# A change to a kernel

A Trainium2 kernel in raw Bass. Each change is traced through the code before it is run; then its result is given, and at the end why.

## The inputs

From the reference program:

~~~python
D_MODEL = 1024
BATCH = 1
SEQ = 128
DEPTH = 1
DEC_BATCH = 1
DEC_SEQ = 1024
PAST_LEN = 256
GRID_W = 64
A_HEADS = 4
A_HEAD_DIM = 64
A_WIDTH = A_HEADS * A_HEAD_DIM
CHUNK = 128
POOL_WINDOWS = (2, 4, 8, 16)
POOL_GROUP = 64
B_WIDTH = len(POOL_WINDOWS) * POOL_GROUP
C_HEADS = 8
QK_NOPE = 64
QK_ROPE = 32
V_DIM = 64
Q_LORA = 384
KV_LORA = 256
C_WIDTH = C_HEADS * V_DIM
MIX_WIDTH = A_WIDTH + B_WIDTH + C_WIDTH
ROPE_AXIS = QK_ROPE // 2
ROPE_THETA = 10000.0
Q_BLOCK = 128
ATTN_SCALE = (QK_NOPE + QK_ROPE) ** -0.5
OFF_U = 0
OFF_V = OFF_U + A_WIDTH
OFF_P = OFF_V + A_WIDTH
OFF_CQ = OFF_P + B_WIDTH
OFF_CKV = OFF_CQ + Q_LORA
OFF_KR = OFF_CKV + KV_LORA
PROJ_COLS = OFF_KR + QK_ROPE
N_EXPERTS = 16
EXPERT_FF = 1024
EC_CAPACITY = 2
NORM_EPS = 1e-6
kernel_name = "hybrid_diffusion_ec_mla_step"
_drawn_inputs = setup_inputs
def setup_inputs(seed: int = 0) -> dict:
    key = jax.random.key(seed)
    ks = jax.random.split(key, 26)
    f32 = jnp.float32
    def nrm(k, shape, scale):
        return jax.random.normal(k, shape, f32) * scale
    return {
        "x_prompt": nrm(ks[0], (BATCH, SEQ, D_MODEL), 1.0),
        "x_sample": nrm(ks[1], (DEC_BATCH, DEC_SEQ, D_MODEL), 1.0),
        "cache_ckv": nrm(ks[2], (DEC_BATCH, DEPTH, PAST_LEN, KV_LORA), 1.0),
        "cache_krope": nrm(ks[3], (DEC_BATCH, DEPTH, PAST_LEN, QK_ROPE), 1.0),
        "c": nrm(ks[4], (DEC_BATCH, D_MODEL), 1.0),
        "c_ctx": nrm(ks[5], (D_MODEL,), 1.0),
        "w_ada": nrm(ks[6], (DEPTH, D_MODEL, 6 * D_MODEL), 0.5 * D_MODEL ** -0.5),
        "b_ada": nrm(ks[7], (DEPTH, 6 * D_MODEL), 0.01),
        "norm1_g": 1.0 + nrm(ks[8], (DEPTH, D_MODEL), 0.05),
        "norm2_g": 1.0 + nrm(ks[9], (DEPTH, D_MODEL), 0.05),
        "w_in": nrm(ks[10], (DEPTH, D_MODEL, PROJ_COLS), D_MODEL ** -0.5),
        "w_s": nrm(ks[11], (DEPTH, A_HEADS, CHUNK, CHUNK), CHUNK ** -0.5),
        "b_s": 1.0 + nrm(ks[12], (DEPTH, A_HEADS, CHUNK), 0.1),
        "w_pool": nrm(ks[13], (DEPTH, len(POOL_WINDOWS), POOL_GROUP, POOL_GROUP), POOL_GROUP ** -0.5),
        "pool_scale": 1.0 + nrm(ks[14], (DEPTH, B_WIDTH), 0.1),
        "q_norm_g": 1.0 + nrm(ks[15], (DEPTH, Q_LORA), 0.05),
        "w_qb": nrm(ks[16], (DEPTH, Q_LORA, C_HEADS * (QK_NOPE + QK_ROPE)), Q_LORA ** -0.5),
        "kv_norm_g": 1.0 + nrm(ks[17], (DEPTH, KV_LORA), 0.05),
        "w_kvb": nrm(ks[18], (DEPTH, KV_LORA, C_HEADS * (QK_NOPE + V_DIM)), KV_LORA ** -0.5),
        "w_out": nrm(ks[19], (DEPTH, MIX_WIDTH, D_MODEL), MIX_WIDTH ** -0.5),
        "w_router": nrm(ks[20], (DEPTH, D_MODEL, N_EXPERTS), D_MODEL ** -0.5),
        "w_e1": nrm(ks[21], (DEPTH, N_EXPERTS, D_MODEL, EXPERT_FF), D_MODEL ** -0.5),
        "w_e3": nrm(ks[22], (DEPTH, N_EXPERTS, D_MODEL, EXPERT_FF), D_MODEL ** -0.5),
        "w_e2": nrm(ks[23], (DEPTH, N_EXPERTS, EXPERT_FF, D_MODEL), EXPERT_FF ** -0.5),
        "final_norm_g": 1.0 + nrm(ks[24], (D_MODEL,), 0.05),
    }
def setup_inputs(seed=0):
    import zlib
    import numpy as np
    out = dict(_drawn_inputs(seed))
    spreads = {}
    factors = {'cache_ckv': 8.0,
     'cache_krope': 8.0,
     'b_ada': 4.416,
     'norm2_g': 5.258,
     'b_s': 4.629,
     'pool_scale': 4.017,
     'q_norm_g': 8.0}
    for name, (base, spread) in spreads.items():
        noise = np.random.default_rng([zlib.crc32(name.encode()), seed]).standard_normal(out[name].shape)
        drawn = base * np.exp(spread * noise) if base else spread * noise
        out[name] = __import__('jax').numpy.asarray(drawn.astype(out[name].dtype))
    for name, factor in factors.items():
        out[name] = (out[name] * factor).astype(out[name].dtype)
    return out
~~~

## The kernel

This version passes the check below. Parts that the changes do not touch are left out, as marked.

~~~python
from contextlib import ExitStack
import numpy as np
import concourse.bass as bass
from concourse import mybir
ALU = mybir.AluOpType
ACT = mybir.ActivationFunctionType
F32 = mybir.dt.float32
U32 = mybir.dt.uint32
AX_X = mybir.AxisListType.X
P = 128
D = 1024
KD = D // P
NS, NPR = 1024, 128
T = NS + NPR
NT = T // P
GROUPS = [(0, 512), (512, 512), (1024, 128)]
GTILES = [range(0, 4), range(4, 8), range(8, 9)]
PAST = 256
KEYS = NS + PAST
ALLK = KEYS + NPR
HEADS, NOPE, ROPE, VD = 8, 64, 32, 64
QK = NOPE + ROPE
QL, KVL = 384, 256
SCALE = float(QK) ** -0.5
OFF_V, OFF_P, OFF_CQ, OFF_CKV, OFF_KR, COLS = 256, 512, 768, 1152, 1408, 1440
NE, FF = 16, 1024
CAPS, CAPP = 2 * NS // NE, 2 * NPR // NE
CAP = CAPS + CAPP
EPS = 1e-6
PAD = 8
# ... lines 31 to 36 stand in the diff
    inv = np.zeros((P, 2, FLAT), np.float32)
    for g, w in enumerate((2, 4, 8, 16)):
        left, right = w // 2, w - 1 - w // 2
        for n, at in ((NS, FLAT_AT[0]), (NPR, FLAT_AT[2])):
# ... lines 41 to 53 left out
    q_rope = np.concatenate([np.ones((NOPE, T), np.float32), cos, sin])
    k_rope = np.concatenate([sin, sin, cos, cos])
    return {
        "eye_ones": eye_ones,
# ... lines 58 to 63 stand in the diff
    jobs += [("h", g, k, "DA"[k % 2]) for g in range(3) for k in range(KD)]
    jobs += [("ada", 0, "D"), ("mod", 0, "D")]
# ... lines 66 to 79 left out
    jobs += [("pool", m, g, "A") for m in range(2) for g in range(3)]
    jobs += [("cache_c", "D"), ("cache_r", "D"), ("new", "D")]
# ... lines 82 to 88 stand in the diff
    OUT = [sum(j[-1] == JOBS[n][-1] for j in JOBS[:n + 1]) for n in range(len(JOBS))]
    ctx = ExitStack()
    with ctx:
        def sb(name, shape, dt=F32):
            return ctx.enter_context(nc.sbuf_tensor(name, shape, dt))
        def sem(name):
            return ctx.enter_context(nc.semaphore(name))
        ps = ctx.enter_context(nc.psum_tensor("ps", [P, 8, 512], F32))
        bank = [ps[:, b, :] for b in range(8)]
# ... lines 98 to 100 left out
        creg = sb("creg", [P, 2 * ALLK])
        def view(region, at, *dims):
            n = int(np.prod(dims))
            v = region[:, at:at + n]
            if len(dims) == 2:
                return v.rearrange("p (a b) -> p a b", a=dims[0])
            if len(dims) == 3:
                return v.rearrange("p (a b c) -> p a b c", a=dims[0], b=dims[1])
            return v
# ... lines 110 to 123 left out
        x_again = [view(wreg, 16384 + s * D, D) for s in range(2)]
        x2 = [view(wreg, 18432 + s * D, D) for s in range(2)]
        x2n = [view(wreg, 20480 + s * D, D) for s in range(2)]
# ... lines 127 to 135 left out
        h2T = hT
# ... lines 137 to 140 left out
        mixT = view(mreg, 0, KD, T)
# ... lines 142 to 151 left out
        b_rows = view(creg, 0, 3, 512)
        ckvT = view(creg, 0, 2, ALLK)
        aff = view(creg, 0, T)
# ... lines 155 to 163 stand in the diff
        vT = sb("vT", [P, V_ROWS])
        cond = sb("cond", [P, KD, 32])
        modT = sb("modT", [P, 2, 48])
        gain1 = sb("gain1", [P, 2, KD])
        gain2 = sb("gain2", [P, 2, KD])
        g1_rows = sb("g1_rows", [P, 2, D])
# ... lines 170 to 174 left out
        w_pool_sb = sb("w_pool_sb", [P, 2, P])
        w_r = sb("w_r", [P, KD, NE])
        rt = sb("rt", [P, 2, 512])
# ... lines 178 to 184 stand in the diff
        idx_gp = [sb(f"idx_gp{s}", [P, 1], U32) for s in range(2)]
        idx_s = sb("idx_s", [P, 1], U32)
        idx_sp = sb("idx_sp", [P, 1], U32)
        ss_x, rs_x, rx = stat[:, 0:9], stat[:, 9:18], stat[:, 18:27]
        a_max, a_neg, a_sum, a_rec = (stat[:, 28 + 4 * s:32 + 4 * s] for s in range(4))
        ss2, rs2 = stat[:, 44:46], stat[:, 46:48]
# ... lines 191 to 204 left out
        cond_ok, gain_ok = sem("cond_ok"), sem("gain_ok")
# ... lines 206 to 212 left out
        w_out_in = sem("w_out_in")
        wq_in, wkv_in, wq_ok = sem("wq_in"), sem("wkv_in"), sem("wq_ok")
        proj_mm, q_out, k_out, v_out = sem("proj_mm"), sem("q_out"), sem("k_out"), sem("v_out")
        s_mm, max_ok, neg_ok, exp_ok, rec_ok, norm_ok = (sem(s) for s in (
            "s_mm", "max_ok", "neg_ok", "exp_ok", "rec_ok", "norm_ok"))
        t_mm, t_out, pv_mm, pv_out = (sem(s) for s in ("t_mm", "t_out", "pv_mm", "pv_out"))
        xa_in = [sem(f"xa_in{s}") for s in range(2)]
        x2_st = [sem(f"x2_st{s}") for s in range(2)]
# ... lines 221 to 229 stand in the diff
        idx_ok, sidx_ok = sem("idx_ok"), sem("sidx_ok")
        rows_in = [sem(f"rows_in{s}") for s in range(2)]
        rows_p_in = [sem(f"rows_p_in{s}") for s in range(2)]
        h_mm, silu_ok, hid_ok, y_mm, y_out, tr_mm, tr_out = (sem(s) for s in (
# ... lines 234 to 240 left out
        def evicted(eng, n):
            eng.wait_ge(out_d if JOBS[n][-1] == "D" else out_a, OUT[n])
# ... lines 243 to 249 left out
        def _(sp):
            sp.dma_start(const[:], eye_ones).then_inc(const_in, 16)
# ... lines 252 to 266 left out
            for r in range(3):
                for g in range(4):
                    at = r * 2048 + g * 512
# ... lines 270 to 299 left out
            def head_weights(i):
                sp.dma_start(wq_raw, w_qb[0, :, i * 2 * QK:(i + 1) * 2 * QK].rearrange(
                    "(k p) f -> p k f", p=P)).then_inc(wq_in, 16)
                for k in range(2):
                    for part in range(2):
                        src = w_kvb[0, k * P:(k + 1) * P, i * 2 * P:(i + 1) * 2 * P]
                        src = src.rearrange("p (j c e) -> p j c e", j=2, c=2)[:, :, part, :]
                        sp.dma_start(wkv[:, k, part, :].rearrange("p (j e) -> p j e", j=2), src).then_inc(wkv_in, 16)
            head_weights(0)
            computed(sp, NUM[("pool", 1, 2)])
            sp.dma_start(w_out_sb, w_out[0].rearrange("(k p) f -> p k f", p=P)).then_inc(w_out_in, 16)
            for t in range(2):
                sp.dma_start(x_again[t], tok_rows(x_sample, x_prompt, t)).then_inc(xa_in[t], 16)
            evicted(sp, NUM[("new",)])
            sp.dma_start(new_ckv[0, 0], new_out[:, 0:KVL]).then_inc(new_st, 16)
            sp.dma_start(new_krope[0, 0], new_out[:, KVL:KVL + ROPE]).then_inc(new_st, 16)
            for i in range(1, 4):
# ... lines 317 to 322 stand in the diff
                sp.dma_start(w1[s], w_e1[0, 0, :, s * 512:(s + 1) * 512].rearrange(
                    "(k p) f -> p k f", p=P)).then_inc(w1_in[s], 16)
            for t in range(NT):
                s = t % 2
                sp.wait_ge(x2_ok, t + 1)
                sp.dma_start(x2_dram[t * P:(t + 1) * P, :], x2[s]).then_inc(x2_st[s], 16)
                if t + 2 < NT:
                    sp.dma_start(x_again[s], tok_rows(x_sample, x_prompt, t + 2)).then_inc(xa_in[s], 16)
                sp.wait_ge(x2n_ok, t + 1)
                sp.dma_start(xn_dram[t * P:(t + 1) * P, :], x2n[s]).then_inc(xn_st[s], 16)
            sp.wait_ge(o_mm, 2 * NT)
# ... lines 334 to 336 left out
            for s in range(2):
                sp.wait_ge(x2_st[s], 16 * (5 - s))
                sp.wait_ge(xn_st[s], 16 * (5 - s))
            sp.wait_ge(h2_mm, 2 * NT)
# ... lines 341 to 347 stand in the diff
                    sp.wait_ge(h_mm, e * 16 + 8 * s + 8)
                    sp.dma_start(w1[s], w_e1[0, bass.ds(e + 1, 1), :, s * 512:(s + 1) * 512].rearrange(
                        "e (k p) f -> p (e k) f", p=P)).then_inc(w1_in[s], 16)
                    sp.dma_start(w3[s], w_e3[0, bass.ds(e + 1, 1), :, s * 512:(s + 1) * 512].rearrange(
# ... lines 352 to 365 left out
        def _(pe):
            def project(n, w_at, m, g):
                g0, gn = GROUPS[g]
# ... lines 369 to 537 left out
            def attend(i, fill):
# ... lines 539 to 547 left out
                def weigh(t, half):
# ... lines 549 to 556 left out
                    for kt in tiles:
                        for j in range(2):
                            src = kt if t < NT - 1 else 0
# ... lines 560 to 586 left out
                    fill(n - 14)
# ... lines 588 to 608 stand in the diff
            with pe.Fori(0, 3) as i:
                attend(i, lambda x: queries(i + 1, x))
                keys_values(i + 1)
            attend(3, lambda x: out_proj(x) if x < 4 else None)
            def h2_turn(t):
# ... lines 614 to 662 stand in the diff
                    pe.wait_ge(rows_p_in[b], half * 16 + 16)
                if not (first and k < 2):
                    pe.wait_ge(tr_out, q - 1)
                o = bank[6 + k % 2]
                pe.transpose(o[:, 0:CAPS], x_rows[b][:, k * P:(k + 1) * P], ident)
                pe.transpose(o[:, CAPS:CAP], x_rows_p[b][0:CAPP, k * P:(k + 1) * P],
                             ident[0:CAPP, 0:CAPP]).then_inc(tr_mm, 1)
            def back(e, k, q):
                if k == 0:
                    pe.wait_ge(y_out, e * 8 + 8)
                pe.wait_ge(tr_out, q - 1)
                o = bank[6 + k % 2]
                pe.transpose(o[:, 0:P], yT[:, k, 0:CAPS], ident)
                pe.transpose(o[0:CAPP, P:2 * P], yT[:, k, CAPS:CAP], ident).then_inc(tr_mm, 1)
            def expert(half, b, first=False, final=False):
                e = half * 2 + b
                for f in range(8):
# ... lines 680 to 683 left out
                    for w, o, freed in ((w1, bank[f % 2], silu_ok), (w3, bank[2 + f % 2], hid_ok)):
                        if not (first and f < 2):
                            pe.wait_ge(freed, e * 8 + f - 1)
                        for k in range(KD):
                            if f == 0 and w is w1 and k in (0, KD - 1):
                                pe.wait_ge(tr_out, e * 16 + (8 if first else 0) - (k == 0))
# ... lines 690 to 694 left out
                for dm in range(8):
                    if not (first and dm < 2):
                        pe.wait_ge(y_out, e * 8 + dm - 1)
                    for f in range(8):
# ... lines 699 to 702 left out
                        mm = pe.matmul(bank[4 + dm % 2][:, 0:CAP], w2[f // 4][:, f % 4, dm * P:(dm + 1) * P],
                                       hidT[:, f, :], start=(f == 0), stop=(f == 7))
# ... lines 705 to 711 stand in the diff
            with pe.Fori(0, NE // 2 - 1) as i2:
# ... lines 713 to 718 left out
        def _(act):
# ... lines 720 to 730 left out
            act.activation(rs_x, rs_x, ACT.Sqrt).then_inc(sqrt_ok, 1)
            squares = 0
            for n, job in enumerate(JOBS):
                kind = job[0]
                o = bank[n % 8]
                if kind in ("ckv", "cq"):
                    g0, gn = GROUPS[job[2]]
                    src = ckvT if kind == "ckv" else cqT
                    at = g0 if job[2] < 2 or kind == "cq" else KEYS
# ... lines 740 to 775 left out
                elif kind == "pool":
                    g0, gn = GROUPS[job[2]]
                    a = act.activation(mixT[:, 2 + job[1], g0:g0 + gn], o[:, 0:gn], ACT.Copy,
                                       scale=vT[:, V_PS + job[1]:V_PS + job[1] + 1])
# ... lines 780 to 786 left out
            def attend(i):
                def turned(n, ch):
# ... lines 789 to 791 left out
                    act.activation(probT[:, 2 * (t % 2) + j, ch * 512:ch * 512 + w], bank[6][:, 0:w],
                                   ACT.Copy).then_inc(t_out, 1)
                for n in range(18):
# ... lines 795 to 803 left out
                    src = ps[:, s:s + 3, :].rearrange("p b f -> p (b f)")[:, 0:w]
                    act.activation(prob[n % 2][:, 0:w], src, ACT.Exp, bias=a_neg[:, n % 4:n % 4 + 1], scale=SCALE,
                                   accum_out=a_sum[:, n % 4:n % 4 + 1]).then_inc(exp_ok, 1)
# ... lines 807 to 811 left out
            with act.Fori(0, 3) as i:
                attend(i)
# ... lines 814 to 839 stand in the diff
                    if not (first and f < 2):
                        act.wait_ge(hid_ok, e * 8 + f - 1)
                    act.activation(silu_h[:, f % 2, :], bank[f % 2][:, 0:CAP], ACT.Silu).then_inc(silu_ok, 1)
                for dm in range(8):
                    act.wait_ge(y_mm, e * 8 + dm + 1)
                    for cnd, (a, z) in enumerate(((0, CAPS), (CAPS, CAP))):
                        ins = act.activation(yT[:, dm, a:z], bank[4 + dm % 2][:, a:z], ACT.Copy,
                                             scale=modT[:, cnd, 40 + dm:41 + dm])
                    ins.then_inc(y_out, 1)
# ... lines 849 to 851 left out
            for t in range(NT + 1):
                if t < NT:
# ... lines 854 to 856 left out
                    act.activation(fin_squares[t % 2], x_fin[t], ACT.Square, accum_out=ss_x[:, t:t + 1]).then_inc(fss_ok, 1)
                if t > 0:
                    act.wait_ge(fvar_ok, t)
                    act.activation(rs_x[:, t - 1:t], rs_x[:, t - 1:t], ACT.Sqrt).then_inc(fsqrt_ok, 1)
        @block.vector
        def _(dve):
# ... lines 863 to 870 left out
            def fold_wq(i):
                dve.wait_ge(wq_in, i * 16 + 16)
                for k in range(3):
# ... lines 874 to 876 left out
                    src = raw[:, :, NOPE:QK].rearrange("p j (b s e) -> p j b s e", b=2, s=2)
# ... lines 878 to 1018 left out
            def highest(i, n):
# ... lines 1020 to 1022 left out
                src = ps[:, s:s + 3, :].rearrange("p b f -> p (b f)")[:, 0:w]
# ... lines 1024 to 1032 left out
            def attend(i, more):
                def weighed(t):
                    dve.wait_ge(pv_mm, i * NT + t + 1)
                    dve.tensor_copy(mreg[:, bass.ds(i * T + 4 * T + t * P, P)], bank[7][:, 0:P]).then_inc(pv_out, 1)
                for n in range(18):
# ... lines 1038 to 1043 left out
                    dve.wait_ge(exp_ok, i * 18 + n + 1)
                    dve.reciprocal(a_rec[:, r:r + 1], a_sum[:, r:r + 1]).then_inc(rec_ok, 1)
                    dve.wait_ge(rec_ok, i * 18 + n + 1)
                    dve.tensor_scalar(prob[n % 2][:, 0:w], prob[n % 2][:, 0:w], a_rec[:, r:r + 1], None,
                                      ALU.mult).then_inc(norm_ok, 1)
# ... lines 1049 to 1057 left out
            keys_values(0)
            with dve.Fori(0, 3) as i:
# ... lines 1060 to 1136 stand in the diff
                    ins = dve.tensor_scalar(xsT[b][:, k, a:z], bank[6 + k % 2][:, a:z], gain2[:, cnd, k:k + 1],
                                            modT[:, cnd, 24 + k:25 + k], ALU.mult, ALU.add)
                ins.then_inc(tr_out, 1)
            def back(e, b, k, q, first=False):
                if k == 0 and not first:
                    dve.wait_ge(added, (e - 1) * 16)
                    dve.wait_ge(added_p, (e - 1) * 16)
# ... lines 1144 to 1152 stand in the diff
                    dve.wait_ge(h_mm, e * 16 + 2 * f + 2)
                    dve.tensor_tensor(hidT[:, f, :], bank[2 + f % 2][:, 0:CAP], silu_h[:, f % 2, :],
                                      ALU.mult).then_inc(hid_ok, 1)
# ... lines 1156 to 1172 left out
            for t in range(NT + 1):
# ... lines 1174 to 1177 left out
                if t > 0:
# ... lines 1179 to 1181 left out
                    dve.scalar_tensor_tensor(out=x_fin[t - 1], in0=x_fin[t - 1], scalar=rx[:, t - 1:t], in1=final_row,
                                             op0=ALU.mult, op1=ALU.mult).then_inc(fin_ok, 1)
        @block.gpsimd
        def _(pool):
            steps = [0]
            def then(ins):
                steps[0] += 1
                ins.then_inc(pool_step, 1)
# ... lines 1190 to 1193 left out
            for m in range(2):
# ... lines 1195 to 1201 left out
                if m == 1:
                    then(pool.tensor_tensor(a[:, 4:FLAT - 4], b[:, 2:FLAT - 6], b[:, 6:FLAT - 2], ALU.add))
                    then(pool.tensor_tensor(b[64:, 8:FLAT - 8], a[64:, 4:FLAT - 12], a[64:, 12:FLAT - 4], ALU.add))
                then(pool.tensor_tensor(a[0:64, :], a[0:64, :], inv_sb[0:64, m, :], ALU.mult))
                then(pool.tensor_tensor(a[64:, :], b[64:, :], inv_sb[64:, m, :], ALU.mult))
# ... lines 1207 to 1212 stand in the diff
                pool.tensor_copy(idx_g[b][:], pick_s[:, e:e + 1])
                pool.tensor_copy(idx_gp[b][0:CAPP, :], pick_p[0:CAPP, e:e + 1]).then_inc(idx_ok, 1)
# ... lines 1215 to 1221 left out
            def scatter(e, b, ready):
                pool.tensor_copy(idx_s[:], pick_s[:, e:e + 1])
                pool.tensor_copy(idx_sp[0:CAPP, :], pick_p[0:CAPP, e:e + 1]).then_inc(sidx_ok, 1)
                pool.wait_ge(sidx_ok, e + 1)
                pool.wait_ge(tr_out, ready)
                pool.indirect_dma_start(out=x2_dram, out_offset=bass.IndirectOffsetOnAxis(ap=idx_s[:], axis=0),
                                        in_=y_rows[b], in_offset=None, compute_op=ALU.add).then_inc(added, 16)
                pool.indirect_dma_start(out=x2_dram,
                                        out_offset=bass.IndirectOffsetOnAxis(ap=idx_sp[0:CAPP, :], axis=0),
                                        in_=y_rows_p[b][0:CAPP, :], in_offset=None,
# ... lines 1232 to 1238 stand in the diff
            gather(0, 0, later=False)
            gather(1, 1, later=False)
# ... lines 1241 to 1243 left out
                scatter(e, e % 2, min(e * 16 + 24, NE * 16))
Q_BANK = (1, 2, 4, 5, 0, 3)
# ... lines 1246 to 1257 stand in the diff
        'w_e1', 'w_e3', 'w_e2', 'final_norm_g']
_OUTS = [(1, NPR, D), (1, NS, D), (1, 1, NPR, KVL), (1, 1, NPR, ROPE)]
# ... lines 1260 to 1273 left out
~~~

## The check

Each version is built for the chip and then run in the instruction-level simulator with its race detector on. The run must end, and the outputs must be finite and agree with the reference within bounds. A version can fail by a data race, a semaphore race, a deadlock, NaN or inf, wrong values, a read of memory that it has not written, or a refusal by the build. The simulator fills memory that was never written with NaN and refuses most reads of bytes that still belong to an earlier tile.

## Change 1, to the kernel above

~~~diff
--- before.py
+++ after.py
@@ -31,6 +31,8 @@
 FLAT = NS + NPR + 4 * PAD
 FLAT_AT = [PAD, PAD + 512, NS + 3 * PAD]
 RING = 6
+R_TILES = (range(0, 5), range(5, 8), range(8, 9))
+PICKED = T + 1124
 V_N1, V_N2, V_C, V_PS, V_QN, V_KN, V_ROWS = 0, 8, 16, 32, 34, 37, 39
 def tables():
     eye_ones = np.concatenate([np.eye(P), np.ones((P, P))], 1).astype(np.float32)
@@ -58,6 +60,7 @@
         "inv_count": inv.reshape(P, 2 * FLAT),
         "q_rope": q_rope,
         "k_rope": k_rope,
+        "flip": np.ascontiguousarray(np.eye(P, dtype=np.float32)[::-1]),
     }
 def plan_jobs():
     jobs = [("vecs", "D"), ("w_s", "D")]
@@ -82,7 +85,7 @@
     return jobs
 def build(nc, x_prompt, x_sample, cache_ckv, cache_krope, c, c_ctx, w_ada, b_ada, norm1_g, norm2_g,
           w_in, w_s, b_s, w_pool, pool_scale, q_norm_g, w_qb, kv_norm_g, w_kvb, w_out, w_router,
-          w_e1, w_e3, w_e2, final_norm_g, eye_ones, inv_count, q_rope, k_rope,
+          w_e1, w_e3, w_e2, final_norm_g, eye_ones, inv_count, q_rope, k_rope, flip,
           y_prompt, y_sample, new_ckv, new_krope):
     JOBS = plan_jobs()
     NUM = {j[:-1]: n for n, j in enumerate(JOBS)}
@@ -155,9 +158,15 @@
         logit = view(creg, T, NT, NE)
         prob_e = view(creg, T + 144, NT, NE)
         r_stat = view(creg, T + 288, 4, NT)
-        top_val = view(creg, T + 324, CAP)
-        top_idx_f = view(creg, T + 468, CAP)
-        picked = view(creg, T + 612, 4, NE)
+        merge_mask = view(creg, T, CAPS)
+        merge_diff = view(creg, T + 144, CAPS)
+        list_val = view(creg, T + 324, 2 * CAPS)
+        list_idx_f = view(creg, T + 580, 2 * CAPS)
+        top_val = view(creg, T + 836, CAP)
+        top_idx_f = view(creg, T + 980, CAP)
+        picked = view(creg, PICKED, 4, NE)
+        list_turned = view(creg, PICKED + 64, 2 * NE)
+        flip_sb = view(creg, PICKED + 96, P)
         const = sb("const", [P, 2 * P])
         ident, ones = const[:, 0:P], const[:, P:2 * P]
         vecs = sb("vecs", [P, P])
@@ -178,7 +187,7 @@
         mod_rows = rt[:, 0, :]
         w_rot = sb("w_rot", [P, KD, ROPE])
         stat = sb("stat", [P, 48])
-        top_idx = sb("top_idx", [NE, CAP], U32)
+        list_idx = sb("list_idx", [NE, CAPS + CAP], U32)
         pick_s = sb("pick_s", [P, NE], U32)
         pick_p = sb("pick_p", [P, NE], U32)
         idx_g = [sb(f"idx_g{s}", [P, 1], U32) for s in range(2)]
@@ -221,9 +230,11 @@
         xn_st = [sem(f"xn_st{s}") for s in range(2)]
         o_mm, o_out, x2_ok, ss2_ok, var2_ok, sqrt2_ok, rec2_ok, x2n_ok = (sem(s) for s in (
             "o_mm", "o_out", "x2_ok", "ss2_ok", "var2_ok", "sqrt2_ok", "rec2_ok", "x2n_ok"))
-        h2_mm, h2_out_a, h2_out_d, lg_mm, lg_out = (sem(s) for s in (
-            "h2_mm", "h2_out_a", "h2_out_d", "lg_mm", "lg_out"))
-        r_mm, r_step, r_exp = sem("r_mm"), sem("r_step"), sem("r_exp")
+        h2_mm, h2_out, lg_mm, lg_out = (sem(s) for s in ("h2_mm", "h2_out", "lg_mm", "lg_out"))
+        tok_mm, shift_ok, r_exp, prob_ok, back_mm, aff_out = (sem(s) for s in (
+            "tok_mm", "shift_ok", "r_exp", "prob_ok", "back_mm", "aff_out"))
+        flip_in, list_ok, flip_mm, turned_ok, merged, picks_mm, picks_ok, r_step = (sem(s) for s in (
+            "flip_in", "list_ok", "flip_mm", "turned_ok", "merged", "picks_mm", "picks_ok", "r_step"))
         w1_in = [sem(f"w1_in{s}") for s in range(2)]
         w3_in = [sem(f"w3_in{s}") for s in range(2)]
         w2_in = [sem(f"w2_in{s}") for s in range(2)]
@@ -317,6 +328,8 @@
                 sp.wait_ge(wq_ok, i)
                 sp.wait_ge(proj_mm, i * 12)
                 head_weights(i)
+            sp.wait_ge(proj_mm, 48)
+            sp.dma_start(flip_sb, flip).then_inc(flip_in, 16)
             sp.wait_ge(pv_mm, 4 * NT)
             sp.wait_ge(new_st, 32)
             for s in range(2):
@@ -341,7 +354,7 @@
             for s in range(2):
                 sp.dma_start(w2[s], w_e2[0, 0, s * 512:(s + 1) * 512, :].rearrange(
                     "(k p) f -> p k f", p=P)).then_inc(w2_in[s], 16)
-            sp.wait_ge(lg_mm, 3)
+            sp.wait_ge(lg_mm, NT)
             sp.dma_start(final_row, final_norm_g.rearrange("(a d) -> a d", a=1).to_broadcast([P, D])).then_inc(frow_in, 16)
             with sp.Fori(0, NE - 1) as e:
                 for s in range(2):
@@ -588,21 +601,25 @@
                 weigh(8, 0)
                 fill(4)
                 fill(5)
-            def out_proj(x):
+            def out_proj(x, ks=range(KD)):
                 t, hf = divmod(x, 2)
-                if x == 0:
-                    pe.wait_ge(w_out_in, 16)
-                    evicted(pe, NUM[("pool", 1, 2)])
-                if hf == 0:
-                    pe.wait_ge(pv_out, 3 * NT + t + 1)
-                if x >= 4:
-                    pe.wait_ge(o_out, x - 3)
-                elif x >= 2:
-                    pe.wait_ge(exp_ok, 69 + x)
-                for k in range(KD):
-                    mm = pe.matmul(bank[O_BANK[x % 4]], mixT[:, k, t * P:(t + 1) * P],
+                if ks[0] == 0:
+                    if x == 0:
+                        pe.wait_ge(w_out_in, 16)
+                        evicted(pe, NUM[("pool", 1, 2)])
+                    if hf == 0:
+                        pe.wait_ge(pv_out, 3 * NT + t + 1)
+                    if x >= 6:
+                        pe.wait_ge(o_out, x - 1)
+                    elif x >= 4:
+                        pe.wait_ge(o_out, x - 3)
+                    elif x >= 2:
+                        pe.wait_ge(exp_ok, 69 + x)
+                for k in ks:
+                    mm = pe.matmul(bank[o_bank(x)], mixT[:, k, t * P:(t + 1) * P],
                                    w_out_sb[:, k, hf * 512:(hf + 1) * 512], start=(k == 0), stop=(k == KD - 1))
-                mm.then_inc(o_mm, 1)
+                if k == KD - 1:
+                    mm.then_inc(o_mm, 1)
             for x in range(6):
                 queries(0, x)
             keys_values(0)
@@ -614,49 +631,84 @@
                 pe.wait_ge(x2n_ok, t + 1)
                 for hf in range(2):
                     if t >= 1:
-                        pe.wait_ge(h2_out_d if hf else h2_out_a, t)
+                        pe.wait_ge(h2_out, 2 * t - 1 + hf)
                     for a in range(4):
                         kk = 4 * hf + a
                         mm = pe.transpose(bank[4 + hf][:, a * P:(a + 1) * P], x2n[t % 2][:, kk * P:(kk + 1) * P], ident)
                     mm.then_inc(h2_mm, 1)
-            def logits(g):
-                g0, gn = GROUPS[g]
-                pe.wait_ge(h2_out_a, GTILES[g][-1] + 1)
-                pe.wait_ge(h2_out_d, GTILES[g][-1] + 1)
-                if g:
-                    pe.wait_ge(lg_out, g)
-                else:
+            def logits(t):
+                pe.wait_ge(h2_out, 2 * t + 2)
+                if t == 0:
                     pe.wait_ge(w_r_in, 16)
                     pe.wait_ge(t_out, 4 * 50)
+                if t >= 4:
+                    pe.wait_ge(lg_out, t - 3)
                 for k in range(KD):
-                    mm = pe.matmul(bank[6][0:NE, 0:gn], w_r[:, k, :], h2T[:, k, g0:g0 + gn],
-                                   start=(k == 0), stop=(k == KD - 1))
+                    mm = pe.matmul(bank[6][0:NE, (t % 4) * P:(t % 4 + 1) * P], w_r[:, k, :],
+                                   h2T[:, k, t * P:(t + 1) * P], start=(k == 0), stop=(k == KD - 1))
                 mm.then_inc(lg_mm, 1)
-            for t in range(2, NT):
+            def by_token(g):
+                pe.wait_ge(lg_out, R_TILES[g][-1] + 1)
+                for t in R_TILES[g]:
+                    mm = pe.transpose(bank[7][:, t * NE:(t + 1) * NE], aff[0:NE, t * P:(t + 1) * P], ident[0:NE, 0:NE])
+                mm.then_inc(tok_mm, 1)
+            def by_expert(g):
+                pe.wait_ge(prob_ok, g + 1)
+                if g:
+                    pe.wait_ge(aff_out, 1)
+                for a, t in enumerate(R_TILES[g]):
+                    o = bank[3] if g == 2 or a == 4 else bank[0]
+                    mm = pe.transpose(o[0:NE, (a % 4) * P:(a % 4 + 1) * P], prob_e[:, t, :], ident)
+                mm.then_inc(back_mm, 1)
+            for t in range(2, 8):
                 out_proj(2 * t)
                 if t == 3:
                     h2_turn(1)
-                out_proj(2 * t + 1)
-                h2_turn(0 if t == 2 else t - 1)
-                if t == 5:
-                    logits(0)
-            h2_turn(NT - 1)
-            logits(1)
-            logits(2)
-            pe.wait_ge(lg_out, 3)
-            for t in range(NT):
-                mm = pe.transpose(bank[7][:, t * NE:(t + 1) * NE], aff[0:NE, t * P:(t + 1) * P], ident[0:NE, 0:NE])
-            mm.then_inc(r_mm, 1)
-            pe.wait_ge(r_step, R_PROB)
-            for t in range(NT):
-                mm = pe.transpose(bank[t // 4][0:NE, (t % 4) * P:(t % 4 + 1) * P], prob_e[:, t, :], ident)
-            mm.then_inc(r_mm, 1)
-            pe.wait_ge(r_step, R_TOP)
+                if t >= 3:
+                    logits(t - 2 if t > 3 else 0)
+                if t == 3:
+                    out_proj(7)
+                    h2_turn(2)
+                    logits(1)
+                elif t == 6:
+                    out_proj(13, range(0, 4))
+                    by_token(0)
+                    out_proj(13, range(4, KD))
+                    h2_turn(5)
+                else:
+                    out_proj(2 * t + 1)
+                    h2_turn(0 if t == 2 else t - 1)
+                if t == 6:
+                    by_expert(0)
+            out_proj(16)
+            logits(6)
+            h2_turn(7)
+            out_proj(17, range(0, 4))
+            logits(7)
+            out_proj(17, range(4, 5))
+            by_token(1)
+            out_proj(17, range(5, KD))
+            by_expert(1)
+            h2_turn(8)
+            logits(8)
+            by_token(2)
+            by_expert(2)
+            pe.wait_ge(list_ok, 1)
+            for a, x in enumerate((list_val, list_idx_f)):
+                mm = pe.transpose(bank[3][:, P + a * NE:P + (a + 1) * NE], x[0:NE, 0:CAPS], ident[0:NE, 0:NE])
+            mm.then_inc(flip_mm, 1)
+            pe.wait_ge(flip_in, 16)
+            pe.wait_ge(turned_ok, 1)
+            for a in range(2):
+                mm = pe.matmul(bank[3][0:NE, (2 + a) * P:(3 + a) * P], list_turned[:, a * NE:(a + 1) * NE], flip_sb,
+                               start=True, stop=True)
+            mm.then_inc(flip_mm, 1)
+            pe.wait_ge(merged, 1)
             pe.transpose(bank[4][:, 0:NE], top_val[0:NE, 0:CAPS], ident[0:NE, 0:NE])
             pe.transpose(bank[4][:, NE:2 * NE], top_idx_f[0:NE, 0:CAPS], ident[0:NE, 0:NE])
             pe.transpose(bank[4][0:CAPP, 2 * NE:3 * NE], top_val[0:NE, CAPS:CAP], ident[0:NE, 0:NE])
             pe.transpose(bank[4][0:CAPP, 3 * NE:4 * NE], top_idx_f[0:NE, CAPS:CAP],
-                         ident[0:NE, 0:NE]).then_inc(r_mm, 1)
+                         ident[0:NE, 0:NE]).then_inc(picks_mm, 1)
             def gathered(half, b, k, q, first=False):
                 if k == 0:
                     pe.wait_ge(rows_in[b], half * 16 + 16)
@@ -705,7 +757,7 @@
                     mm.then_inc(y_mm, 1)
                     if not final:
                         gathered(half + b, 1 - b, dm, e * 16 + 8 + dm)
-            pe.wait_ge(r_step, R_PICK)
+            pe.wait_ge(picks_ok, 1)
             for k in range(KD):
                 gathered(0, 0, k, k, first=True)
             expert(0, 0, first=True)
@@ -814,26 +866,42 @@
                 keys_out(i + 1)
             attend(3)
             def h2_evict(t):
-                act.wait_ge(h2_mm, 2 * t + 1)
                 cnd = t // 8
-                for a in range(4):
-                    ins = act.activation(h2T[:, a, t * P:(t + 1) * P], bank[4][:, a * P:(a + 1) * P], ACT.Identity,
-                                         bias=modT[:, cnd, 24 + a:25 + a], scale=gain2[:, cnd, a:a + 1])
-                ins.then_inc(h2_out_a, 1)
+                for hf in range(2):
+                    act.wait_ge(h2_mm, 2 * t + 1 + hf)
+                    for a in range(4):
+                        kk = 4 * hf + a
+                        ins = act.activation(h2T[:, kk, t * P:(t + 1) * P], bank[4 + hf][:, a * P:(a + 1) * P],
+                                             ACT.Identity, bias=modT[:, cnd, 24 + kk:25 + kk],
+                                             scale=gain2[:, cnd, kk:kk + 1])
+                    ins.then_inc(h2_out, 1)
+            def router_exp(g):
+                a, z = R_TILES[g][0], R_TILES[g][-1] + 1
+                act.wait_ge(shift_ok, g + 1)
+                act.activation(prob_e[:, a:z, :], logit[:, a:z, :], ACT.Exp).then_inc(r_exp, 1)
             act.wait_ge(gain_ok, 2)
             for t in range(NT):
+                s = t % 2
+                if t == 6:
+                    router_exp(0)
+                if t == 3:
+                    h2_evict(0)
+                    h2_evict(1)
+                elif t > 3:
+                    h2_evict(t - 1)
+                if t == 8:
+                    router_exp(1)
                 act.wait_ge(x2_ok, t + 1)
                 if t >= 2:
-                    act.wait_ge(xn_st[t % 2], 16 * (t // 2))
+                    act.wait_ge(xn_st[s], 16 * (t // 2))
                     act.wait_ge(h2_mm, 2 * (t - 1))
-                act.activation(x2n[t % 2], x2[t % 2], ACT.Square, accum_out=ss2[:, t % 2:t % 2 + 1]).then_inc(ss2_ok, 1)
+                act.activation(x2n[s], x2[s], ACT.Square, accum_out=ss2[:, s:s + 1]).then_inc(ss2_ok, 1)
                 act.wait_ge(var2_ok, t + 1)
-                act.activation(rs2[:, t % 2:t % 2 + 1], ss2[:, t % 2:t % 2 + 1], ACT.Sqrt).then_inc(sqrt2_ok, 1)
-                if t >= 1:
-                    h2_evict(t - 1)
-            h2_evict(NT - 1)
-            act.wait_ge(r_step, R_SHIFT)
-            act.activation(prob_e, logit, ACT.Exp).then_inc(r_exp, 1)
+                act.activation(rs2[:, s:s + 1], ss2[:, s:s + 1], ACT.Sqrt).then_inc(sqrt2_ok, 1)
+                act.wait_ge(rec2_ok, t + 1)
+                act.activation(x2n[s], x2[s], ACT.Copy, scale=rs2[:, s:s + 1]).then_inc(x2n_ok, 1)
+            h2_evict(8)
+            router_exp(2)
             def expert(e, first=False):
                 for f in range(8):
                     act.wait_ge(h_mm, e * 16 + 2 * f + 1)
@@ -1060,77 +1128,132 @@
                 attend(i, True)
                 keys_values(i + 1)
             attend(3, False)
-            def h2_evict(t):
-                dve.wait_ge(h2_mm, 2 * t + 2)
-                cnd = t // 8
-                for a in range(4):
-                    kk = 4 + a
-                    ins = dve.tensor_scalar(h2T[:, kk, t * P:(t + 1) * P], bank[5][:, a * P:(a + 1) * P],
-                                            gain2[:, cnd, kk:kk + 1], modT[:, cnd, 24 + kk:25 + kk], ALU.mult, ALU.add)
-                ins.then_inc(h2_out_d, 1)
-            def logits_out(g):
-                g0, gn = GROUPS[g]
-                dve.wait_ge(lg_mm, g + 1)
-                dve.tensor_copy(aff[0:NE, g0:g0 + gn], bank[6][0:NE, 0:gn]).then_inc(lg_out, 1)
-            dve.wait_ge(gain_ok, 2)
-            for t in range(NT):
-                s, cnd = t % 2, t // 8
-                if t >= 2:
+            def o_evict(x):
+                t, hf = divmod(x, 2)
+                s = t % 2
+                if hf == 0 and t >= 2:
                     dve.wait_ge(x2_st[s], 16 * (t // 2))
-                    dve.wait_ge(ss2_ok, t - 1)
-                for hf in range(2):
-                    x = 2 * t + hf
-                    dve.wait_ge(o_mm, x + 1)
-                    dve.tensor_tensor(x2[s][:, hf * 512:(hf + 1) * 512], bank[O_BANK[x % 4]],
-                                      g1_rows[:, cnd, hf * 512:(hf + 1) * 512], ALU.mult).then_inc(o_out, 1)
-                dve.wait_ge(o_out, 2 * t + 2)
-                dve.wait_ge(xa_in[s], 16 * (t // 2 + 1))
-                dve.tensor_tensor(x2[s], x2[s], x_again[s], ALU.add).then_inc(x2_ok, 1)
+                    dve.wait_ge(x2n_ok, t - 1)
+                dve.wait_ge(o_mm, x + 1)
+                dve.tensor_tensor(x2[s][:, hf * 512:(hf + 1) * 512], bank[o_bank(x)],
+                                  g1_rows[:, t // 8, hf * 512:(hf + 1) * 512], ALU.mult).then_inc(o_out, 1)
+            def norm2(t):
+                s = t % 2
                 dve.wait_ge(ss2_ok, t + 1)
                 dve.tensor_scalar(ss2[:, s:s + 1], ss2[:, s:s + 1], 1.0 / D, EPS, ALU.mult, ALU.add).then_inc(var2_ok, 1)
                 dve.wait_ge(sqrt2_ok, t + 1)
                 dve.reciprocal(rs2[:, s:s + 1], rs2[:, s:s + 1]).then_inc(rec2_ok, 1)
-                dve.wait_ge(rec2_ok, t + 1)
-                dve.tensor_scalar(x2n[s], x2[s], rs2[:, s:s + 1], None, ALU.mult).then_inc(x2n_ok, 1)
-                if t >= 1:
-                    h2_evict(t - 1)
-                if t == 5:
-                    logits_out(0)
-            h2_evict(NT - 1)
-            logits_out(1)
-            logits_out(2)
+            def logits_out(t):
+                dve.wait_ge(lg_mm, t + 1)
+                dve.tensor_copy(aff[0:NE, t * P:(t + 1) * P], bank[6][0:NE, (t % 4) * P:(t % 4 + 1) * P]).then_inc(lg_out, 1)
             done = [0]
             def routed(ins):
                 done[0] += 1
                 ins.then_inc(r_step, 1)
                 dve.wait_ge(r_step, done[0])
-            dve.wait_ge(r_mm, 1)
-            routed(dve.tensor_copy(logit.rearrange("p t e -> p (t e)"), bank[7][:, 0:NT * NE]))
-            routed(dve.tensor_reduce(r_stat[:, 0, :], logit, AX_X, ALU.max))
-            routed(dve.tensor_tensor(logit, logit, r_stat[:, 0, :].unsqueeze(2).to_broadcast([P, NT, NE]), ALU.subtract))
-            assert done[0] == R_SHIFT
-            dve.wait_ge(r_exp, 1)
-            routed(dve.tensor_reduce(r_stat[:, 1, :], prob_e, AX_X, ALU.add))
-            routed(dve.reciprocal(r_stat[:, 2, :], r_stat[:, 1, :]))
-            routed(dve.tensor_tensor(prob_e, prob_e, r_stat[:, 2, :].unsqueeze(2).to_broadcast([P, NT, NE]), ALU.mult))
-            assert done[0] == R_PROB
-            dve.wait_ge(r_mm, 2)
-            routed(dve.tensor_copy(aff[0:NE, :], ps[0:NE, 0:3, :].rearrange("p b f -> p (b f)")[:, 0:T]))
-            for cnd, (a, z, at, cap) in enumerate(((0, NS, 0, CAPS), (NS, T, CAPS, CAPP))):
-                for r in range(cap // 8):
-                    v = top_val[0:NE, at + 8 * r:at + 8 * r + 8]
+            def shifted(g):
+                a, z = R_TILES[g][0], R_TILES[g][-1] + 1
+                dve.wait_ge(tok_mm, g + 1)
+                routed(dve.tensor_copy(logit[:, a:z, :].rearrange("p t e -> p (t e)"), bank[7][:, a * NE:z * NE]))
+                routed(dve.tensor_reduce(r_stat[:, 0, a:z], logit[:, a:z, :], AX_X, ALU.max))
+                dve.tensor_tensor(logit[:, a:z, :], logit[:, a:z, :],
+                                  r_stat[:, 0, a:z].unsqueeze(2).to_broadcast([P, z - a, NE]),
+                                  ALU.subtract).then_inc(shift_ok, 1)
+            def normalised(g):
+                a, z = R_TILES[g][0], R_TILES[g][-1] + 1
+                dve.wait_ge(r_exp, g + 1)
+                routed(dve.tensor_reduce(r_stat[:, 1, a:z], prob_e[:, a:z, :], AX_X, ALU.add))
+                routed(dve.reciprocal(r_stat[:, 2, a:z], r_stat[:, 1, a:z]))
+                dve.tensor_tensor(prob_e[:, a:z, :], prob_e[:, a:z, :],
+                                  r_stat[:, 2, a:z].unsqueeze(2).to_broadcast([P, z - a, NE]),
+                                  ALU.mult).then_inc(prob_ok, 1)
+            def probs_out(g):
+                a = R_TILES[g][0] * P
+                n = len(R_TILES[g]) * P
+                dve.wait_ge(back_mm, g + 1)
+                first = bank[3] if g == 2 else bank[0]
+                ins = dve.tensor_copy(aff[0:NE, a:a + min(n, 512)], first[0:NE, 0:min(n, 512)])
+                if n > 512:
+                    ins = dve.tensor_copy(aff[0:NE, a + 512:a + n], bank[3][0:NE, 0:n - 512])
+                ins.then_inc(aff_out, 1)
+                dve.wait_ge(aff_out, g + 1)
+            def pick(g, rounds):
+                a, z = R_TILES[g][0] * P, (R_TILES[g][-1] + 1) * P
+                vals = top_val[0:NE, CAPS:CAP] if g == 2 else list_val[0:NE, g * CAPS:(g + 1) * CAPS]
+                cap = CAPP if g == 2 else CAPS
+                for r in rounds:
+                    v = vals[:, 8 * r:8 * r + 8]
+                    at = g * CAPS + 8 * r
                     routed(dve.max(v, aff[0:NE, a:z]))
-                    dve.max_index(top_idx[:, at + 8 * r:at + 8 * r + 8], v, aff[0:NE, a:z])
-                    routed(dve.match_replace(aff[0:NE, a:z], v, aff[0:NE, a:z], -1.0))
-            routed(dve.tensor_copy(top_idx_f[0:NE, :], top_idx[:]))
-            routed(dve.tensor_scalar(top_idx_f[0:NE, CAPS:CAP], top_idx_f[0:NE, CAPS:CAP], float(NS), None, ALU.add))
-            assert done[0] == R_TOP
-            dve.wait_ge(r_mm, 3)
+                    ins = dve.max_index(list_idx[:, at:at + 8], v, aff[0:NE, a:z])
+                    if r < cap // 8 - 1:
+                        ins = dve.match_replace(aff[0:NE, a:z], v, aff[0:NE, a:z], -1.0)
+                    routed(ins)
+            dve.wait_ge(gain_ok, 2)
+            for t in range(6):
+                o_evict(2 * t)
+                if t >= 3:
+                    logits_out(t - 2 if t > 3 else 0)
+                o_evict(2 * t + 1)
+                if t == 3:
+                    logits_out(1)
+                norm2(t)
+            o_evict(12)
+            logits_out(4)
+            shifted(0)
+            normalised(0)
+            o_evict(13)
+            norm2(6)
+            probs_out(0)
+            pick(0, range(0, 2))
+            o_evict(14)
+            logits_out(5)
+            pick(0, range(2, 6))
+            o_evict(15)
+            pick(0, range(6, 7))
+            norm2(7)
+            pick(0, range(7, 8))
+            o_evict(16)
+            logits_out(6)
+            pick(0, range(8, 10))
+            logits_out(7)
+            shifted(1)
+            normalised(1)
+            o_evict(17)
+            probs_out(1)
+            pick(0, range(10, 11))
+            norm2(8)
+            pick(0, range(11, 13))
+            logits_out(8)
+            shifted(2)
+            pick(0, range(13, 14))
+            normalised(2)
+            pick(0, range(14, 16))
+            dve.tensor_copy(list_idx_f[0:NE, 0:CAPS], list_idx[:, 0:CAPS]).then_inc(list_ok, 1)
+            probs_out(2)
+            pick(1, range(0, 8))
+            dve.wait_ge(flip_mm, 1)
+            dve.tensor_copy(list_turned, bank[3][:, P:P + 2 * NE]).then_inc(turned_ok, 1)
+            pick(2, range(0, 2))
+            pick(1, range(8, 16))
+            for out, src, base in ((list_idx_f[0:NE, CAPS:2 * CAPS], list_idx[:, CAPS:2 * CAPS], R_TILES[1][0] * P),
+                                   (top_idx_f[0:NE, CAPS:CAP], list_idx[:, 2 * CAPS:CAPS + CAP], NS)):
+                routed(dve.tensor_copy(out, src))
+                routed(dve.tensor_scalar(out, out, float(base), None, ALU.add))
+            dve.wait_ge(flip_mm, 2)
+            first_v, first_i = bank[3][0:NE, 2 * P:3 * P], bank[3][0:NE, 3 * P:4 * P]
+            last_v, last_i = list_val[0:NE, CAPS:2 * CAPS], list_idx_f[0:NE, CAPS:2 * CAPS]
+            mask, diff = merge_mask[0:NE, :], merge_diff[0:NE, :]
+            dve.tensor_tensor(mask, first_v, last_v, ALU.is_ge)
+            dve.tensor_tensor(top_val[0:NE, 0:CAPS], first_v, last_v, ALU.max)
+            routed(dve.tensor_tensor(diff, first_i, last_i, ALU.subtract))
+            routed(dve.tensor_tensor(diff, diff, mask, ALU.mult))
+            dve.tensor_tensor(top_idx_f[0:NE, 0:CAPS], diff, last_i, ALU.add).then_inc(merged, 1)
+            dve.wait_ge(picks_mm, 1)
             dve.tensor_copy(picked[:, 0, :], bank[4][:, 0:NE])
             dve.tensor_copy(picked[0:CAPP, 2, :], bank[4][0:CAPP, 2 * NE:3 * NE])
             dve.tensor_copy(pick_s[:], bank[4][:, NE:2 * NE])
-            routed(dve.tensor_copy(pick_p[0:CAPP, :], bank[4][0:CAPP, 3 * NE:4 * NE]))
-            assert done[0] == R_PICK
+            dve.tensor_copy(pick_p[0:CAPP, :], bank[4][0:CAPP, 3 * NE:4 * NE]).then_inc(picks_ok, 1)
             def gathered(b, k, q):
                 dve.wait_ge(tr_mm, q + 1)
                 for cnd, (a, z) in enumerate(((0, CAPS), (CAPS, CAP))):
@@ -1144,9 +1267,9 @@
                 dve.wait_ge(tr_mm, q + 1)
                 o = bank[6 + k % 2]
                 dve.tensor_scalar(y_rows[b][:, k * P:(k + 1) * P], o[:, 0:P],
-                                  creg[:, bass.ds(T + 612 + e, 1)], None, ALU.mult)
+                                  creg[:, bass.ds(PICKED + e, 1)], None, ALU.mult)
                 dve.tensor_scalar(y_rows_p[b][0:CAPP, k * P:(k + 1) * P], o[0:CAPP, P:2 * P],
-                                  creg[0:CAPP, bass.ds(T + 612 + 2 * NE + e, 1)], None, ALU.mult).then_inc(tr_out, 1)
+                                  creg[0:CAPP, bass.ds(PICKED + 2 * NE + e, 1)], None, ALU.mult).then_inc(tr_out, 1)
             def expert(e, b, first=False, unscattered=False, final=False):
                 for f in range(8):
                     dve.wait_ge(silu_ok, e * 8 + f + 1)
@@ -1207,6 +1330,10 @@
                 pool.tensor_tensor(a, a, p, ALU.subtract).then_inc(diff_ok, 1)
             computed(pool, NUM[("kr", 2)])
             pool.memset(cache_r, 0.0).then_inc(crope_zero, 1)
+            for t in range(NT):
+                pool.wait_ge(o_out, 2 * t + 2)
+                pool.wait_ge(xa_in[t % 2], 16 * (t // 2 + 1))
+                pool.tensor_tensor(x2[t % 2], x2[t % 2], x_again[t % 2], ALU.add).then_inc(x2_ok, 1)
             def gather(e, b, later=True):
                 if later:
                     pool.wait_ge(h_mm, (e - 2) * 16 + 1)
@@ -1232,7 +1359,7 @@
                                         compute_op=ALU.add).then_inc(added_p, 16)
                 pool.wait_ge(added, (e + 1) * 16)
                 pool.wait_ge(added_p, (e + 1) * 16)
-            pool.wait_ge(r_step, R_PICK)
+            pool.wait_ge(picks_ok, 1)
             for s in range(2):
                 pool.wait_ge(xn_st[s], 16 * (5 - s))
                 pool.wait_ge(x2_st[s], 16 * (5 - s))
@@ -1246,12 +1373,10 @@
 K_GROUPS = ((0, 512), (512, 512), (1024, 384))
 V_BANK, V_TILES = (5, 3, 4), (4, 4, 3)
 CHUNK_TILES = (4, 4, 2)
-O_BANK = (1, 2, 0, 3)
+def o_bank(x):
+    return (1, 2, 0, 3)[x] if x < 4 else 1 + x % 2
 def turns_before(n, ch):
     return 3 * n + ch if n < 16 else 32 + n
-R_SHIFT, R_PROB = 3, 6
-R_TOP = R_PROB + 1 + 2 * (CAP // 8) + 2
-R_PICK = R_TOP + 1
 LAST_SQ = {2 * g + 1: ("sskv", g) for g in range(3)} | {6 + 3 * g + 2: ("ssq", g) for g in range(3)}
 _INS = ['x_prompt', 'x_sample', 'cache_ckv', 'cache_krope', 'c', 'c_ctx', 'w_ada', 'b_ada', 'norm1_g', 'norm2_g',
         'w_in', 'w_s', 'b_s', 'w_pool', 'pool_scale', 'q_norm_g', 'w_qb', 'kv_norm_g', 'w_kvb', 'w_out', 'w_router',
~~~

### Trace

1. Hunks in order.
 - Constants: `R_TILES` (tiles 0-4, 5-7, 8) and `PICKED = T + 1124`; table `flip`, a reversed identity, and a new argument `flip`.
 - creg views: `merge_mask`, `merge_diff`, `list_val`, `list_idx_f`, `top_val`, `top_idx_f`, `picked`, `list_turned`, `flip_sb`. `top_idx` becomes `list_idx [16, 272]` U32.
 - Semaphores: `h2_out` replaces two; `r_mm` is split; `r_step` becomes DVE-only.
 - sp: loads `flip_sb` after `proj_mm >= 48`; `final_row` waits `lg_mm >= NT`.
 - PE: `out_proj` banks, per-tile logits, `by_token`, `by_expert`, flip matmuls.
 - ACT: all h2 evictions, the x2n scaling, `router_exp` per group.
 - DVE: `o_evict`, per-group router, top-k over lists, a merge.
 - Pool: residual add `x2 += x_again`. Gather and scatter wait on `picks_ok`.

2. creg layout, with T = 1152 and CAPS = 128, CAP = 144. `logit` T..T+144, `prob_e` T+144..288, `r_stat` T+288..324, `list_val` T+324..580, `list_idx_f` T+580..836, `top_val` T+836..980, `top_idx_f` T+980..1124, `picked` T+1124..1188, `list_turned` T+1188..1220, `flip_sb` T+1220..1348. The end is 2500, below 2*ALLK = 2816. `merge_mask` T..T+128 lies on logit; `merge_diff` T+144..272 lies on prob_e. Both are written after `flip_mm >= 2`, after every softmax, so logit and prob_e are dead (PE's `by_expert(2)` precedes the flips on its queue).

3. Does the early `flip_sb` DMA land on live bytes? It covers creg 2372..2500, inside `ckvT` (2 x 1408, k=1 columns 964..1092). The last ckvT readers are key and value projections on PE, counted by `proj_mm`; head_weights(i) waits `i*12`, so 48 stands for four rounds of 12. Queries use 6 and keys_values the rest, and the same count lets wkv be overwritten, so 48 is the last keys_values(3). The third Fori trip runs `queries(3)` and `keys_values(3)`, giving 48 in total. Other early writers into creg: `aff`, `logit` come later, after `lg_mm`, whose PE matmuls wait on `t_out 200`. The skipped lines could hold another reader (cq and others), yet none is printed. Closed as far as printed. That semaphore is waited for by SP before `pv_mm`, in SP's order; no cycle, since proj_mm precedes attend(3).

4. `out_proj` banks. x 0..3: banks 1,2,0,3; x>=4: 1 + x%2, so even on bank 1, odd on bank 2. x=4 bank 1 needs x=0 evicted: `o_out >= 1`. x=5 bank 2 needs x=1: `o_out >= 2`. x=6 bank 1 needs x=4: `o_out >= 5`; x=7: 6. Right. Calls 13 and 17 in pieces: the waits run only with `ks[0]==0`, and the increment only at k == 7. Bank 2 accumulates alone between pieces; the interposed transposes go to bank 7. Bank 0 and 3: x=2 (bank 0) evicted by o_out 3, x=3 (bank 3) by o_out 4, long before `by_expert(0)`.

5. h2 turn. Banks 4 and 5. `h2_turn(t)` hf=0 waits `h2_out >= 2t-1`, hf=1 `2t`: eviction of (t-1, hf) is number 2(t-1)+hf+1 = 2t-1+hf. Right. PE order: t=2: h2_turn(0); t=3: out 6, h2_turn(1), logits(0), out 7, h2_turn(2), logits(1); t=4: out 8, logits(2), out 9, h2_turn(3); t=5: logits(3), h2_turn(4); t=6: out 12, logits(4), 13a, by_token(0), 13b, h2_turn(5), by_expert(0); t=7: out 14, logits(5), out 15, h2_turn(6). Then out 16, logits(6), h2_turn(7), and so on. by_token(0) needs lg_out 5, tiles 0..4 done. Right.

6. ACT order: t=0,1,2 norms; t=3: evict 0, evict 1, norm 3; t=4: evict 3! At t=4 the call is `h2_evict(t - 1)` = 3. At t=3 it evicts 0 and 1 only.7. Is tile 2 evicted elsewhere? The loop gives t=3: tiles 0, 1; t=4: 3; t=5: 4; t=6: 5; t=7: 6; t=8: 7; after the loop `h2_evict(8)`. The printed ACT loop is whole, and no other engine increments `h2_out`: DVE's own `h2_evict` was removed. Tile 2 has no eviction; eight calls give 16 increments in total against 18 wanted.

8. Following it by count. After ACT's t=3 evictions `h2_out` is 4. ACT then runs norm 3: `x2_ok >= 4`, `xn_st[1] >= 16`, `h2_mm >= 4`, all reachable. At t=4 ACT first calls `h2_evict(3)`, whose wait is `act.wait_ge(h2_mm, 2 * t + 1 + hf)` = 7. PE at that time has turned tiles 0, 1, 2: `h2_mm` = 6 (turn 2 needed `h2_out >= 3` and 4, met, and `x2n_ok >= 3`, met). PE does logits(1) with `h2_out >= 4`, then t=4: out_proj(8), waiting `o_out >= 7`, which DVE gives. Then logits(2): `pe.wait_ge(h2_out, 2 * t + 2)` = 6. `h2_out` is 4.

9. Can anything free either? PE cannot reach `h2_turn(3)`, the only further source of `h2_mm`, because it sits at logits(2) in its own in-order stream. ACT, the only source of `h2_out`, sits on `h2_mm >= 7`. DVE at t=4 after o_evict(8) waits in `logits_out(2)` for `lg_mm >= 3`; it holds 2. Pool waits for `o_out >= 10`; SP for `x2_ok >= 5`. All five engines are parked, and no DMA in flight raises these semaphores.

10. Is there a fault met earlier? The Pool add: `x2[s]` written by DVE, `o_out >= 2t+2` and `xa_in` precede it, and both operands are SBUF, legal for GpSimd. The next DVE write of slot s waits `x2_st` and `x2n_ok >= t-1`, i.e. ACT's last read of the old tile. `ss2`/`rs2`: ss2_ok, var2_ok, sqrt2_ok, rec2_ok chain each access.

11. Bank 6 needs a look: logits(0) fills columns 0-127 and logits(1) columns 128-255, and only t>=4 waits `lg_out`. DVE's `logits_out(0)` reads bank 6, partitions 0-15, while PE's logits(1) might write the same bank and quadrant. No wait orders those two. The Trainium skill's PSUM page says two engines on one bank and quadrant at once collide even at disjoint columns. In between PE has out_proj(7) (eight 512-column matmuls) and the tile 2 transposes, while the copy is of 128 columns, and DVE must only finish o_evict(6) first, so an overlap in time is unlikely, though not excluded. It is a possible fault, not a certain one.

12. The later parts, briefly. Merge: the first list is reversed by `flip`, so max(first[127-i], last[i]) pairs a descending with an ascending list, which selects the top 128; index bases are 640 and 1024. `list_idx` regions 0, 128, 256 match `g * CAPS`. These are never reached.

13. Ranking: the wait cycle ACT (`h2_mm >= 7`) against PE (`h2_out >= 6`) arises on every schedule, from the skipped tile 2. The bank 6 overlap depends on timing. The forecast is a deadlock around tile 2 of the second norm.

Verdict before the run: it deadlocks (chance of passing: 3 in 100).

### Result

The version failed with a data race.

~~~text
PsumBankConflict: PSUM bank conflict (core 0): PE WRITE(ps) and the earlier DVE READ(ps) both use PSUM bank 6, partitions 0-31, and nothing orders them: the earlier instruction is DVE instruction #535 and engine PE is only synchronized with DVE instructions through #533.
Prior Instruction I-5840 : DVE TensorCopy wait:S[lg_mm]>=1 out=[dt.float32@creg_set:[[2816, 16], [1, 128]]] in=[dt.float32@ps_set+3072:[[4096, 16], [1, 128]]]  update:S[lg_out]++1
Current Instruction I-2550 :  PE Matmult wait:S[h2_out]>=4 out=[dt.float32@ps_set+3200:[[4096, 16], [1, 128]]] in=[dt.float32@hreg_set+128:[[9216, 128], [1, 128]], dt.float32@w_r_set:[[128, 128], [1, 16]]] start_tensor_calc=True stop_tensor_calc=False tile_size=(128, 32) tile_position=(0, 0) 
~~~

## Trying a fix

Step 11 found it: `logits(1)` writes bank 6 while the DVE read at +3072, `logits_out(0)` (#535), is unordered; PE knows DVE only through #533. The flip transposes repeat this on bank 3 against `probs_out(2)`. Steps 6 to 9 give tile 2's missing eviction.

~~~diff
--- before.py
+++ after.py
@@ -642,6 +642,6 @@
                     pe.wait_ge(w_r_in, 16)
                     pe.wait_ge(t_out, 4 * 50)
-                if t >= 4:
-                    pe.wait_ge(lg_out, t - 3)
+                if t >= 1:
+                    pe.wait_ge(lg_out, t)
                 for k in range(KD):
                     mm = pe.matmul(bank[6][0:NE, (t % 4) * P:(t % 4 + 1) * P], w_r[:, k, :],
@@ -695,4 +695,5 @@
             by_expert(2)
             pe.wait_ge(list_ok, 1)
+            pe.wait_ge(aff_out, 3)
             for a, x in enumerate((list_val, list_idx_f)):
                 mm = pe.transpose(bank[3][:, P + a * NE:P + (a + 1) * NE], x[0:NE, 0:CAPS], ident[0:NE, 0:NE])
@@ -888,4 +889,5 @@
                     h2_evict(0)
                     h2_evict(1)
+                    h2_evict(2)
                 elif t > 3:
                     h2_evict(t - 1)
~~~

Each `logits(t)` now follows the copy of tile t - 1, and `aff_out >= 3` puts the flip transposes after `probs_out(2)`. `h2_evict(2)` brings `h2_out` to 18. PE turns tile 2 before needing ACT's norm 3, and DVE reaches each logits copy without later PE work, so no printed cycle appears. The remaining risk is the early `flip_sb` load over `ckvT`, where a left-out reader could race, and the untested merge. Chance of passing: 81 in 100.

The patched version passed the check.

The run confirms that the three hunks together pass (not run on a chip). It tests no hunk alone, so neither the need for the bank 3 wait nor the tile 2 hang is shown by a run; both rest on reading the code. The patch cures the race by real ordering. It gives up letting `logits(t)` run beside the copy of tile t - 1, so the four column slots of bank 6 no longer serve a purpose.

## Why change 1 failed

The bank and the quadrant decide, not the columns: the message names both, and the Trainium skill's PSUM page says that different engines must be kept apart by bank × quadrant. Before the change `if g: pe.wait_ge(lg_out, g)` made each group's copy finish before the next group's matmuls.

On a chip an actual overlap raises `PSUM_COLLISION` and gives wrong data; the eight matmuls of `out_proj(7)` and tile 2's transposes lie between, so the odds are small, but nothing excludes it.

The trace in hindsight. Step 11 found the exact pair, then weighed it by duration: "a possible fault, not a certain one". The check asks whether anything orders the two accesses, so the missing `lg_out` wait is reported without a timed overlap. Step 13 then ranked the deadlock first. PE's order, given in step 5, runs `logits(1)` at t = 3 and `logits(2)` at t = 4, so the race is met before the cycle.

Steps 6 to 9 hold on the cycle itself. The patched version adds `h2_evict(2)` at t = 3 of ACT's loop. That the failing version would hang there is not run.

Step 12 passed over another place of the same kind. `list_ok` is raised before `probs_out(2)`, which reads bank 3, while the first flip transposes write bank 3 after waiting only for `list_ok`. The patched version adds `pe.wait_ge(aff_out, 3)`. That the failing version would be stopped there is not run.

To carry over. When one PSUM bank is divided into column slots so that waits can be relaxed, any two accesses by different engines anywhere in one bank and quadrant, reads and writes alike, still need an ordering. Rank such a missing order by where it falls in program order, not by how likely the overlap is in time.
